# A change to a kernel

A Trainium2 kernel in raw Bass. Each change is traced through the code before it is run; then its result is given, and at the end why.

## The inputs

From the reference program:

~~~python
D_MODEL = 1024
BATCH = 1
SEQ = 256
DEPTH = 2
HEAD_DIM = 64
N_TOK_HEADS = 12
N_KV_HEADS = 3
GQA_GROUP = N_TOK_HEADS // N_KV_HEADS
N_MEM_HEADS = 4
N_MEM = 256
Q_W = N_TOK_HEADS * HEAD_DIM
KV_W = N_KV_HEADS * HEAD_DIM
QM_W = N_MEM_HEADS * HEAD_DIM
IN_W = Q_W + 2 * KV_W + QM_W
MIX_WIDTH = Q_W + QM_W
D_FF = -(-8 * D_MODEL // (3 * 256)) * 256
N_MIXERS = 3
BLOCK = 128
A_RADIUS = 128
C_GROUPS = ((128, 1), (512, 4), (2048, 16))
ROPE_THETA = 500000.0
ROPE_DIMS = HEAD_DIM // 4
AXIAL_THETA = 10000.0
GRID_W = 64
EPS = 1e-6
N_A = (DEPTH + 2) // N_MIXERS
N_B = (DEPTH + 1) // N_MIXERS
ATTN_SCALE = HEAD_DIM ** -0.5
Q_BLOCK = 128
D_FF_2 = 2816
NEG_BIG = -1e30
FORCE_SCORE = 1e9
A_HEADS = 6
A_Q_RANK = 192
A_KV_RANK = 128
A_NOPE = 64
A_ROPE = 32
A_V = 64
B_HEADS = 6
B_KV_GROUPS = 2
B_HPG = B_HEADS // B_KV_GROUPS
B_DH = 64
B_ROT = B_DH // 4
CMP_LEN = 32
CMP_STRIDE = 16
SLC_LEN = 64
SLC_TOPN = 16
WINDOW = 512
C_HEADS = 4
C_DH = 32
C_ROT = C_DH // 4
def setup_inputs(seed=0):
    out = dict(first_inputs(seed))
    for name, value in second_inputs(seed + 1).items():
        if name != "x":
            out[name + "_2"] = value
    return out
def setup_inputs(seed=0):
    import zlib
    import numpy as np
    out = dict(_drawn_inputs(seed))
    spreads = {}
    factors = {'mem_norm_g': 4.317,
     'attn_sink': 8.0,
     'qk_norm_g': 8.0,
     'g_ffn_pre': 2.711,
     'g_ffn_post': 3.699,
     'ffn1_norm_2': 8.0,
     'mix_norm_2': 7.398,
     'mla_q_norm_2': 8.0,
     'mla_kv_norm_2': 8.0,
     'nsa_pe_k_2': 8.0,
     'nsa_pe_v_2': 6.298,
     'nsa_phi_k1_2': 4.716,
     'nsa_phi_k2_2': 4.316,
     'diff_lq1_2': 8.0,
     'diff_lk1_2': 8.0,
     'diff_lq2_2': 8.0,
     'diff_lk2_2': 8.0,
     'diff_sub_norm_2': 55.524,
     'ffn2_norm_2': 8.0,
     'final_norm_2': 8.262}
    for name, (base, spread) in spreads.items():
        noise = np.random.default_rng([zlib.crc32(name.encode()), seed]).standard_normal(out[name].shape)
        drawn = base * np.exp(spread * noise) if base else spread * noise
        out[name] = jnp.asarray(drawn.astype(out[name].dtype))
    for name, factor in factors.items():
        out[name] = (out[name] * factor).astype(out[name].dtype)
    return out
~~~

## The kernel

This version passes the check below. Parts that the changes do not touch are left out, as marked.

~~~python
from contextlib import ExitStack
import concourse.bass as bass
from concourse import mybir
import numpy as np
F32 = mybir.dt.float32
F32R = mybir.dt.float32r
BF16 = mybir.dt.bfloat16
I32 = mybir.dt.int32
ALU = mybir.AluOpType
ACT = mybir.ActivationFunctionType
AX = mybir.AxisListType
P = 128
SEQ = 256
NT = SEQ // P
D = 1024
KC = D // P
DFF = 2816
NG = DFF // 256
UW = 2048
RING = 3
AHEAD = RING - 1
# ... lines 22 to 26 left out
W_IN1 = 1408
# ... lines 28 to 49 left out
C_ID, C_CM, C_RV, C_RP, C_AX, C_IF, C_UP, C_LO = np.cumsum([0, 128, 30, 2, 32, 128, 28, 128]).tolist()
# ... lines 51 to 74 left out
        self.name, self.sem, self.noted, self.n = name, sem, noted, 0
    def mark(self, key=None, by=1):
        self.n += by
        self.noted[self.name, key] = self.n
        return by
    def at(self, key):
        return self.noted.get((self.name, key), 1)
# ... lines 82 to 90 left out
        self.slot, self.sources, self.by, self.scale, self.rows = slot, sources, by, scale, rows
class Part:
# ... lines 93 to 100 left out
    def before(self, task):
# ... lines 102 to 171 left out
def build(nc, a, noted):
    with ExitStack() as ctx:
        room = [16512]
        def sb(name, cols, dt=F32, at=None):
# ... lines 176 to 187 left out
        gain = [sb(f"gain{s}", D) for s in range(2)]
        junk_at = room[0]
        junk = sb("junk", D)
# ... lines 191 to 193 left out
        sumsq, rstd = sb("sumsq", 96), sb("rstd", 96)
        half, half_rstd = sb("half", 96), sb("half_rstd", NT)
# ... lines 196 to 206 left out
        osum = sb("osum", NT * D)
# ... lines 208 to 220 left out
        memt = sb("memt", 2 * KC * SEQ, F32R)
# ... lines 222 to 246 left out
        pair = [ctx.enter_context(nc.psum_tensor(f"pair{i}", [P, 1024], F32)) for i in range(2)]
        bank = [pair[i // 2][:, 512 * (i % 2):512 * (i % 2 + 1)] for i in range(4)] + [
            ctx.enter_context(nc.psum_tensor(f"bank{i}", [P, 512], F32)) for i in range(4, 8)]
        G_B, U_B, ACC = pair[0], pair[1], bank[4:8]
        TURN = bank[0:4]
        S_B, PT_B, O_B, QT_B = pair, bank[4:6], bank[6], bank[7]
        x = x_at[:, :].rearrange("p (t n) -> p t n", t=NT)
        h = h_at[:, :].rearrange("p (t n) -> p t n", t=NT)
        osm = osum[:, :].rearrange("p (t n) -> p t n", t=NT)
        proj = proj_at[:, :].rearrange("p (t n) -> p t n", t=NT)
        ident = cst[:, C_ID:C_ID + P]
# ... lines 258 to 260 left out
        def xt_chunk(t, half):
            return half[:, t * P:(t + 1) * P]
# ... lines 263 to 265 left out
        def rows(w, first):
            return w[bass.ds(first, 256), :].rearrange("(m p) n -> p m n", p=P)
        def plan_projection(w, parts):
            for first, _ in parts:
                units.append(columns(w, first))
        WHOLE = [(c, 256) for c in range(0, D, 256)]
        ffns = []
        def plan_ffn(wg, wu, wd, last=False):
            ffns.append((len(units), wg, wu, wd, last))
            units.extend([None] * (3 * NG))
# ... lines 276 to 293 left out
        GAIN_USED = [("osum", 0), ("fsum", 0), ("osum", 1), ("fsum", 1)]
        def norm_column(j):
            return 64 + 2 * j
        def norm_of(f):
            return 3 + 4 * f if f < 2 else 9 + 3 * (f // 2 - 1) + 2 * (f % 2)
        def sem(name):
            return ctx.enter_context(nc.semaphore(name))
        def sig(name):
            return Signal(name, sem(name), noted)
        raw_landed = [sem(f"raw_landed{s}") for s in range(RING)]
        hi_ready, lo_ready, unit_used = sem("hi_ready"), sem("lo_ready"), sem("unit_used")
        gates_ready, silu_ready, hidden_ready, hidden_hi, hidden_lo, half_used = (
            sem(n) for n in ("gates_ready", "silu_ready", "hidden_ready", "hidden_hi", "hidden_lo",
# ... lines 307 to 312 stand in the diff
        layer_landed, phi_landed = sem("layer_landed"), sem("phi_landed")
        out_stored = sem("out_stored")
        squares, head_squares, rstd_ready = sig("squares"), sig("head_squares"), sig("rstd_ready")
        rows_ready, turned, turned_hi, turned_lo = (
            sig(n) for n in ("rows_ready", "turned", "turned_hi", "turned_lo"))
        proj_out, prep_ready, small_act = sig("proj_out"), sig("prep_ready"), sig("small_act")
# ... lines 319 to 328 left out
        def token_rows(src, t, col, width):
            if src == "proj":
                return proj[:, t, col:col + width]
            which, n = {"q96": (q96, A_H * A_DK), "k96": (k96, A_H * A_DK), "v6": (v6, A_H * HD)}[src]
# ... lines 333 to 337 left out
        def slot(i, first, last, lo=0, hi=SEQ):
            src, at = slot_home(i)
            return src[first:last, (i - at) * SEQ + lo:(i - at) * SEQ + hi]
        def window_bank(part, name):
            return bank[part.early.index(name) % 4] if name in part.early else QT_B
        def window_slots(w):
            src, first = slot_home(w.slot)
            at = (w.slot - first) * SEQ
            return src[0:w.rows, at:at + SEQ * len(w.sources)]
# ... lines 347 to 351 left out
        rstd_rows, rstd_diag = proj_at[:, 0:SEQ], junk[:, 0:SEQ]
# ... lines 353 to 372 left out
        def _(sp):
            sp.dma_start(cst[:, :], a["constants"][:, 0:C_W]).then_inc(consts_landed, 16)
            at = 0
            for src in gain_rows:
                n = src.shape[0]
                sp.dma_start(proj_at[at:at + n, 512:640], src).then_inc(rows_landed, 16)
                at += n
            sp.dma_start(h, a["mem"][0].rearrange("(t p) n -> p t n", p=P)).then_inc(mem_landed, 16)
            sp.dma_start(proj_at[:, 0:2 * P], a["constants"][:, C_UP:]).then_inc(consts_landed, 16)
            def load(u, src, i=0):
# ... lines 383 to 385 left out
                parts = src.shape[1]
# ... lines 387 to 390 left out
            while u < TOTAL:
                if u == 2:
                    sp.dma_start(x, a["x"][0].rearrange("(t p) n -> p t n", p=P)).then_inc(x_landed, 16)
# ... lines 394 to 402 left out
                load(u + 4, rows(wd, 0))
                with sp.Fori(0, 4) as i:
                    for j in range(2):
                        load(u + 5 + 3 * j, columns(wg, 512 * i + 256 * (j + 2)), i)
                        load(u + 6 + 3 * j, columns(wu, 512 * i + 256 * (j + 2)), i)
                        load(u + 7 + 3 * j, rows(wd, 512 * i + 256 * (j + 1)), i)
                load(u + 29, columns(wg, 256 * 10))
                load(u + 30, columns(wu, 256 * 10))
                load(u + 31, rows(wd, 256 * 9))
                load(u + 32, rows(wd, 256 * 10))
                u += 3 * NG
# ... lines 414 to 418 left out
        def _(pool):
            def zero(view, key):
                pool.memset(view, 0.0).then_inc(pool_order.sem, pool_order.mark(key))
            def load_gain(j):
                if j >= 2:
                    pool.wait_ge(prep_ready.sem, prep_ready.at(GAIN_USED[j - 2]))
                pool.dma_start(gain[j % 2][:, :], gains[j].partition_broadcast(P))\
                    .then_inc(gain_landed[j % 2], 16)
            def power(scales, key, source=squares):
                pool.wait_ge(source.sem, source.at(key))
                for lo, hi, n in scales:
                    pool.tensor_scalar(sumsq[:, lo:hi], sumsq[:, lo:hi], 1.0 / n, EPS, ALU.mult,
                                       ALU.add).then_inc(pool_order.sem, pool_order.mark())
                pool.wait_ge(pool_order.sem, pool_order.n)
                lo, hi = scales[0][0], scales[-1][1]
                pool.tensor_tensor(rstd[:, lo:hi], sumsq[:, lo:hi], half[:, lo:hi], ALU.pow)\
                    .then_inc(rstd_ready.sem, rstd_ready.mark(key))
            pool.memset(half[:, :], -0.5).then_inc(pool_order.sem, pool_order.mark())
# ... lines 437 to 441 left out
                           allow_slow_non_contiguous=True)\
                .then_inc(tables_landed, 16)
            load_gain(0)
            load_gain(1)
# ... lines 446 to 462 stand in the diff
                if l:
                    pool.wait_ge(turned_lo.sem, turned_lo.at(("o2", 0, 7)))
                else:
                    pool.wait_ge(prep_ready.sem, prep_ready.at(("rows", ("ffn1", 0), 3)))
                for dst, src in (
# ... lines 468 to 477 left out
                ):
                    pool.dma_start(dst, src).then_inc(layer_landed, 16)
                for w, which in enumerate("kv"):
                    for dst, src in (
# ... lines 482 to 486 left out
                    ):
                        pool.dma_start(dst, src).then_inc(phi_landed, 16)
# ... lines 489 to 491 left out
                norm(10 + 3 * l)
                power([(12, 14, A_QR), (14, 16, A_KVR)], ("latent", l))
                for c in (6, 7):
                    power([(4 * c - 8, 4 * c - 4, HD)], ("sub", l, c), head_squares)
                norm(11 + 3 * l)
            norm(15)
        @block.scalar
        def _(act):
            def split_hi(u, i=0):
                s = u % RING
                act.wait_ge(raw_landed[s], 16 * (u // RING + 1) + 32 * i)
                if u >= RING:
                    act.wait_ge(unit_used, u - RING + 1 + 6 * i)
                act.activation(w_hi[s][:, :], raw[s][:, :], ACT.Copy).then_inc(hi_ready, 1)
            def squares_of(src, j):
                for t in range(NT):
                    c = norm_column(j) + t
                    act.activation(junk[:, :], src[:, t, :], ACT.Square, accum_out=sumsq[:, c:c + 1])\
                       .then_inc(squares.sem, squares.mark(("norm", j)))
                    act.wait_ge(squares.sem, squares.n)
            def turn_hi(name, j, to=xt, used=None):
                for p in range(4):
                    act.wait_ge(turned.sem, turned.at((name, p)))
                    if used and p == 0:
                        act.wait_ge(unit_used, used)
                    for e in range(2):
                        c = 2 * p + e
# ... lines 519 to 525 stand in the diff
                    if u0 + k + AHEAD < TOTAL:
                        split_hi(u0 + k + AHEAD)
# ... lines 528 to 534 stand in the diff
                            act.wait_ge(head_squares.sem, head_squares.at(("qk", k - 3)))
                        for t in range(NT):
                            o = 512 * (k % 2) + 256 * t
                            act.activation(osum[:, o:o + 256], src[:, t, :], ACT.Square, scale=factor[t])\
                               .then_inc(small_act.sem, small_act.mark(("qk squares", k)))
                    for t in range(NT):
                        act.activation(proj[:, t, col:col + new], src[:, t, 256 - new:], ACT.Copy,
                                       scale=factor[t])\
                           .then_inc(proj_out.sem, proj_out.mark(("unit", u0 + k)))
                    if after and k in after:
                        after[k]()
            def out_projection(u0, norm=False):
# ... lines 547 to 558 stand in the diff
                base = NG * f
                def gate_cross_out(g, p):
                    act.wait_ge(unit_used, gate_done(u0, g))
                    act.activation(by_m(gate_sum[p]), cross_half(G_B), ACT.Copy).then_inc(gate_cross, 1)
                def group(g, p, first=False):
# ... lines 564 to 567 left out
                    act.wait_ge(unit_used, gate_done(u0, g) + 1)
# ... lines 569 to 591 left out
            def copy_windows(part, l, name):
                w = part.windows[name]
                act.wait_ge(heads_turned.sem, heads_turned.at((l, part is SECOND, name)))
                act.activation(window_slots(w), window_bank(part, name)[0:w.rows, 0:SEQ * len(w.sources)],
# ... lines 596 to 650 left out
            act.wait_ge(prep_ready.sem, prep_ready.at("gains_t"))
            turn_hi("mem", 0, memt)
            squares_of(h, 0)
            u = 0
            for l in range(2):
# ... lines 656 to 662 stand in the diff
                            4: lambda: copy_windows(part, l, "q 45")})
                u += 8
                attend(part, l)
                out_projection(u, True)
                u += 4
                turn_hi(("ffn", l), 3 + 4 * l)
                squares_of(x, 3 + 4 * l)
# ... lines 670 to 685 stand in the diff
            act.activation(cos2[:, :], angle[:, 56:112], ACT.Sin)\
               .then_inc(small_act.sem, small_act.mark("angles"))
            for l in range(2):
                turn_hi(("ffn1", l), 9 + 3 * l)
                squares_of(x, 9 + 3 * l)
                ffn(2 + 2 * l)
                u += 3 * NG
                turn_hi(("mix2", l), 10 + 3 * l)
                squares_of(x, 10 + 3 * l)
                def latent_squares():
                    act.wait_ge(proj_out.sem, proj_out.n)
                    for t in range(NT):
                        for o, (lo, hi) in ((12, (0, A_QR)), (14, (A_QR, A_QR + A_KVR))):
                            act.activation(junk[:, 512:512 + hi - lo], proj[:, t, lo:hi], ACT.Square,
                                           accum_out=sumsq[:, o + t:o + t + 1])\
                               .then_inc(squares.sem, squares.mark(("latent", l)))
                            act.wait_ge(squares.sem, squares.n)
# ... lines 703 to 706 left out
                def latent_queries():
                    for t in range(NT):
                        for b in range(2):
                            act.wait_ge(small_mm.sem, small_mm.at(("uq", l, t, b)))
                            act.activation(q96[:, t * 576 + 288 * b:t * 576 + 288 * (b + 1)],
                                           bank[2 * t + b][:, 0:288], ACT.Copy)\
                               .then_inc(small_act.sem, small_act.mark(("uq", l)))
                def gates():
                    act.wait_ge(proj_out.sem, proj_out.n)
# ... lines 716 to 718 left out
                def latent_keys():
                    k6 = k96[:, 0:576].rearrange("p (h w) -> p h w", h=A_H)
                    v3 = v6[:, 0:384].rearrange("p (h w) -> p h w", h=A_H)
                    for b in range(2):
                        act.wait_ge(small_mm.sem, small_mm.at(("ukv", l, 0, b)))
                        kv = bank[b][:, 0:384].rearrange("p (h w) -> p h w", h=3)
# ... lines 725 to 739 left out
                def back_out(c):
                    act.wait_ge(small_mm.sem, small_mm.at(("back", l, c)))
                    src = QT_B[:, 0:SEQ]
# ... lines 743 to 756 left out
                projection(u, UNITS2, 0, 1, 10 + 3 * l,
# ... lines 758 to 767 left out
                ffn(3 + 2 * l)
                u += 3 * NG
            act.wait_ge(prep_ready.sem, prep_ready.at(("rows", "final", 3)))
            squares_of(x, 15)
        @block.vector
        def _(dve):
            def link(ins, signal=dve_order, key=None):
                ins.then_inc(signal.sem, signal.mark(key))
                dve.wait_ge(signal.sem, signal.n)
            def split_lo(u, i=0):
                s = u % RING
                dve.wait_ge(hi_ready, u + 1 + 6 * i)
                dve.tensor_tensor(w_lo[s][:, :], raw[s][:, :], w_hi[s][:, :].bitcast(F32), ALU.subtract)\
                   .then_inc(lo_ready, 1)
            def turn_lo(name, j, to=xt):
                for p in range(4):
                    dve.wait_ge(turned_hi.sem, turned_hi.at((name, p)))
                    for e in range(2):
                        c = 2 * p + e
                        dve.scalar_tensor_tensor(lo_half(to, c), TURN[p][:, SEQ * e:SEQ * (e + 1)],
                                                 gain_t(j, c), hi_half(to, c).bitcast(F32), ALU.mult,
                                                 ALU.subtract)\
                           .then_inc(turned_lo.sem, turned_lo.mark((name, p)))
            def projection(u0, n, prepare=None):
                for k in range(n):
                    if u0 + k + AHEAD < TOTAL:
                        split_lo(u0 + k + AHEAD)
                    if prepare and k:
                        dve.wait_ge(proj_out.sem, proj_out.at(("unit", u0 + k - 1)))
                        prepare(k - 1)
# ... lines 798 to 817 stand in the diff
                def add_cross(g, p):
                    dve.wait_ge(gate_cross, base + g + 1)
                    dve.tensor_tensor(by_m(gate_sum[p]), main_half(G_B), by_m(gate_sum[p]), ALU.add)\
                       .then_inc(gate_summed, 1)
                def gates(g, p, first=False):
# ... lines 823 to 828 left out
                def group(g, p):
                    dve.wait_ge(up_cross, base + g + 1)
                    dve.tensor_tensor(by_m(up_sum[p]), main_half(U_B), by_m(up_sum[p]), ALU.add)\
                       .then_inc(up_summed, 1)
                    dve.wait_ge(silu_ready, base + g + 1)
                    dve.wait_ge(up_summed, base + g + 1)
# ... lines 835 to 839 left out
                n = norm_column(norm_of(f))
                dve.wait_ge(rstd_ready.sem, rstd_ready.at(("norm", norm_of(f))))
                for t in range(NT):
                    link(dve.tensor_scalar(rstd_diag[:, P * t:P * (t + 1)], ident, rstd[:, n + t:n + t + 1],
                                           None, ALU.mult), prep_ready, ("diagonal", f))
                link(dve.tensor_scalar(half_rstd[:, :], rstd[:, n:n + 2], 0.5, None, ALU.mult))
                split_lo(u0 + 2)
                add_cross(0, 0)
                split_lo(u0 + 3)
                dve.wait_ge(small_mm.sem, small_mm.at(("rstd rows", f)))
                link(dve.tensor_copy(rstd_rows, ACC[0][:, 0:SEQ]), prep_ready, ("rstd rows", f))
                gates(0, 0, True)
                group(0, 0)
                split_lo(u0 + 4)
                gates(1, 1)
                split_lo(u0 + 5)
                group(1, 1)
                split_lo(u0 + 6)
                with dve.Fori(0, 4) as i:
                    for j in range(2):
                        split_lo(u0 + 7 + 3 * j, i)
                        gates(2 * i + j + 2, j)
                        split_lo(u0 + 8 + 3 * j, i)
# ... lines 863 to 877 left out
            def attend(part, l, hooks={}):
                second = part is SECOND
                N = len(part.pairs)
                def maximum(n):
# ... lines 882 to 893 left out
                    if part is FIRST0 and pr.factor:
# ... lines 895 to 900 left out
                        dve.tensor_tensor(of_pair(sinkt, i), of_pair(negmax, n),
                                          sink[:, 2 * i:2 * i + 2].unsqueeze(2).to_broadcast([P, 2, NT]),
                                          ALU.add).then_inc(sink_shift.sem, sink_shift.mark(n))
# ... lines 904 to 1011 left out
            for l in range(2):
# ... lines 1013 to 1026 left out
                def rotate_heads(k):
# ... lines 1028 to 1032 left out
                    rotate(v[:, :, :, 0:8], v[:, :, :, 8:16], table(0), table(1), [P, NT, n, 8],
                           prep_ready, ("piece", l, k))
# ... lines 1035 to 1040 left out
                def sum_heads(k):
                    first = 24 + 8 * k
                    dve.wait_ge(small_act.sem, small_act.at(("qk squares", k)))
                    link(dve.tensor_reduce(sumsq[:, first:first + 8],
                                           osum[:, 512 * (k % 2):512 * (k % 2 + 1)]
                                           .rearrange("p (h d) -> p h d", d=HD), AX.X, ALU.add),
                         head_squares, ("qk", k - 1))
                def norm_heads(k):
# ... lines 1049 to 1053 left out
                    def steps(t):
                        qk = proj[:, t, col:col + HD * n].rearrange("p (h d) -> p h d", d=HD)
                        factor = rstd[:, first + 4 * t:first + 4 * t + n].unsqueeze(2)
# ... lines 1057 to 1060 left out
                        t1, t2 = (junk[:, o:o + m].rearrange("p (h s f) -> p h s f", h=n, s=2)
                                  for o in (256 * t, 256 * t + 128))
                        return [(qk, qk, factor.to_broadcast([P, n, HD]), ALU.mult),
                                (t1, x1, s1, ALU.mult), (t2, x2, s2, ALU.mult), (x1, x1, c1, ALU.mult),
                                (x1, x1, t2, ALU.subtract), (x2, x2, c2, ALU.mult), (x2, x2, t1, ALU.add)]
                    dve.wait_ge(rstd_ready.sem, rstd_ready.at(("qk", k - 1)))
                    pairs = list(zip(steps(0), steps(1)))
                    for i, pair in enumerate(pairs):
                        for out, in0, in1, op in pair:
# ... lines 1070 to 1074 left out
                            else:
                                dve.wait_ge(dve_order.sem, dve_order.n)
                                ins.then_inc(prep_ready.sem, prep_ready.mark(("piece", l, k)))
                part = (FIRST0, FIRST1)[l]
                projection(u + 2, 6, (prepare0, prepare1)[l])
# ... lines 1080 to 1111 stand in the diff
                        dve.wait_ge(unit_used, u)
                    else:
                        dve.wait_ge(half_used, f + 1)
                    for t in range(NT):
                        xs = x[:, t, 512 * b:512 * (b + 1)]
                        dve.scalar_tensor_tensor(xs, ACC[2 * t + b][:, :], half_rstd[:, t:t + 1], xs,
                                                 ALU.mult, ALU.add)\
                           .then_inc(prep_ready.sem, prep_ready.mark(("rows", following, 2 * b)))
                    prep_ready.mark(("rows", following, 2 * b + 1), 0)
            dve.wait_ge(small_act.sem, small_act.at("angles"))
            for l in range(2):
                lam_init = 0.8 - 0.6 * float(np.exp(-0.3 * l))
                turn_lo(("ffn1", l), 9 + 3 * l)
                ffn(2 + 2 * l)
                u += 3 * NG
                add_ffn(2 + 2 * l, ("mix2", l))
                turn_lo(("mix2", l), 10 + 3 * l)
# ... lines 1129 to 1136 left out
                def latents():
                    dve.wait_ge(rstd_ready.sem, rstd_ready.at(("latent", l)))
                    for t in range(NT):
                        for o, (lo, hi) in ((12, (0, A_QR)), (14, (A_QR, A_QR + A_KVR))):
                            link(dve.scalar_tensor_tensor(proj[:, t, lo:hi], proj[:, t, lo:hi],
                                                          rstd[:, o + t:o + t + 1], small[:, lo:hi],
                                                          ALU.mult, ALU.mult), prep_ready, ("latent", l))
                    rope(proj[:, :, A_QR + A_KVR:B0], 1, A_ROPE, 0, 16)
                def latents_out():
                    dve.wait_ge(small_mm.sem, small_mm.at(("latent", l)))
                    link(dve.tensor_copy(lat_t[:, 0:256], bank[2][:, 0:256]))
                    link(dve.tensor_copy(lat_t[0:HD, 256:512], bank[2][0:HD, 256:512]))
                    link(dve.tensor_copy(lat_t[:, 512:768], bank[3][:, 0:256]), prep_ready, ("lat_t", l))
                k6 = k96[:, :].rearrange("p (t h w) -> p t h w", t=NT, h=A_H)
                def latent_keys():
                    for t in range(1, NT):
                        for b in range(2):
                            dve.wait_ge(small_mm.sem, small_mm.at(("ukv", l, t, b)))
                            kv = bank[2 * t + b][:, 0:384].rearrange("p (h w) -> p h w", h=3)
# ... lines 1156 to 1249 left out
                def diff_norm(c):
                    dve.wait_ge(rstd_ready.sem, rstd_ready.at(("sub", l, c)))
# ... lines 1252 to 1293 left out
                projection(u, 9, prepare)
                u += 9
                attend(SECOND, l, hooks)
                for k in range(4):
                    split_lo(u + k + AHEAD)
                    dve.wait_ge(unit_used, u + k + 1)
                    xs = x[:, :, 256 * k:256 * (k + 1)]
                    link(dve.tensor_tensor(xs, ACC[k][:, :].rearrange("p (t n) -> p t n", t=NT), xs, ALU.add),
                         prep_ready, ("rows", ("ffn2", l), k))
                u += 4
                turn_lo(("ffn2", l), 11 + 3 * l)
                ffn(3 + 2 * l)
                u += 3 * NG
                add_ffn(3 + 2 * l, "final" if l else ("ffn1", 1))
            n = norm_column(15)
            dve.wait_ge(rstd_ready.sem, rstd_ready.at(("norm", 15)))
            dve.wait_ge(gain_landed[0], 48)
            for t in range(NT):
                dve.scalar_tensor_tensor(h[:, t, :], x[:, t, :], rstd[:, n + t:n + t + 1], gain[0][:, :],
# ... lines 1313 to 1315 left out
        def _(pe):
            def turn_piece(name, p, src=x, landed=None):
                if landed:
                    pe.wait_ge(landed, 16)
                else:
                    pe.wait_ge(prep_ready.sem, prep_ready.at(("rows", name, p)))
                if name == ("mix", 0):
                    pe.wait_ge(turned_lo.sem, turned_lo.at(("mem", p)))
                for e in range(2):
                    for t in range(NT):
                        c = 2 * p + e
# ... lines 1327 to 1332 stand in the diff
            def three(out, hi, lo, w_h, w_l, first, last):
                pe.matmul(out, hi, w_h, start=first, stop=False)
# ... lines 1335 to 1341 stand in the diff
                    if before and k in before:
                        before[k]()
                    pe.wait_ge(lo_ready, u0 + k + 1)
                    if seq + k >= 4:
                        pe.wait_ge(proj_out.sem, proj_out.at(("unit", u0 + k - 4)))
                    for t in range(NT):
                        for c in order:
                            if chunks and k == 0 and t == 0:
# ... lines 1350 to 1359 stand in the diff
                base = NG * f
                def wide(u, i, out, first=False):
                    s = u % RING
                    pe.wait_ge(lo_ready, u + 1 + 6 * i)
                    w = [v[s][:, :].rearrange("p (c n) -> p c n", c=KC) for v in (w_hi, w_lo)]
                    for m in range(2):
                        for c in range(KC):
                            if first and m == 0 and c % 2 == 0:
                                pe.wait_ge(turned_lo.sem, turned_lo.at((pieces, c // 2)))
                            cols = slice(P * m, P * (m + 1))
                            pe.matmul(out[:, 512 * m:512 * (m + 1)], w[0][:, c, cols],
                                      xt[:, 2 * SEQ * c:2 * SEQ * (c + 1)], start=(c == 0), stop=False)
                            last = pe.matmul(out[:, 512 * m + SEQ:512 * (m + 1)], w[1][:, c, cols],
                                             hi_half(xt, c), start=False, stop=(c == KC - 1))
                    return last
                def gate_up(u, i, g):
                    pe.wait_ge(gate_summed, base + g)
                    wide(u, i, G_B).then_inc(unit_used, 1)
                    pe.wait_ge(up_summed, base + g)
                    wide(u + 1, i, U_B).then_inc(unit_used, 1)
                def down(u, i, g, p, first, last_group):
# ... lines 1381 to 1388 stand in the diff
                                             hid_lo[p][:, lo:lo + P],
# ... lines 1390 to 1396 stand in the diff
                wide(u0 + 1, 0, U_B).then_inc(unit_used, 1)
                pe.wait_ge(prep_ready.sem, prep_ready.at(("diagonal", f)))
                pe.matmul(ACC[0][:, 0:SEQ], ones[:, :], rstd_diag, start=True, stop=True)\
                  .then_inc(small_mm.sem, small_mm.mark(("rstd rows", f)))
                gate_up(u0 + 2, 0, 1)
                pe.wait_ge(prep_ready.sem, prep_ready.at(("rstd rows", f)))
# ... lines 1403 to 1410 left out
            def bank_free(part, l, task):
                prev = part.before(task)
# ... lines 1413 to 1423 left out
            def turn_windows(part, l, name, ready=()):
# ... lines 1425 to 1433 left out
                for m, (src, col) in enumerate(w.sources):
                    for t in range(NT):
                        out = window_bank(part, name)[:, SEQ * m + P * t:SEQ * m + P * (t + 1)]
                        last = pe.transpose(out[0:w.rows, :], token_rows(src, t, col, w.rows), ident)
                last.then_inc(heads_turned.sem, heads_turned.mark((l, part is SECOND, name)))
            def attend(part, l, task_of, ready, last_unit):
# ... lines 1440 to 1468 left out
                def turn_probs(n):
                    kind = part.pairs[n].kind
                    if n == 0:
                        pe.wait_ge(proj_out.sem, proj_out.at(("unit", last_unit)))
# ... lines 1473 to 1482 left out
                def values(n):
# ... lines 1484 to 1502 left out
                    for t in range(NT):
                        first = P * t if pr.kind == CAUSAL else 0
                        for u, unit in enumerate(pr.units):
                            src, col = unit.value
                            last = pe.matmul(o[u][:, first:SEQ], token_rows(src, t, col, HD),
# ... lines 1508 to 1528 left out
            pe.transpose(ACC[3][:, 0:88], proj_at[0:88, 512:640], ident[0:88, 0:88])\
              .then_inc(small_mm.sem, small_mm.mark("gains_t"))
            turn("mem", h, mem_landed)
            pe.wait_ge(prep_ready.sem, prep_ready.at("gains_t"))
# ... lines 1533 to 1542 stand in the diff
                def windows(*names):
                    ready = {"mem q": (proj_out, ("unit", u + 2)), "mem k": (proj_out, ("unit", u)),
                             "k 01": (prep_ready, ("piece", l, 2)), "k 12": (prep_ready, ("piece", l, 1)),
                             "q 45": (prep_ready, ("piece", l, 2))}
                    for name in names:
                        turn_windows(part, l, name, [ready[name]])
                projection(u + 2, 6, 4, seq=2, pieces=("mix", l),
                           before={2: lambda: windows("mem q", "mem k"), 4: lambda: windows("k 12"),
                                   5: lambda: windows("k 01", "q 45")})
# ... lines 1552 to 1564 stand in the diff
                def latents():
                    pe.wait_ge(prep_ready.sem, prep_ready.at(("latent", l)))
                    for t in range(NT):
                        pe.transpose(bank[2][:, P * t:P * (t + 1)], proj[:, t, 0:P], ident)
                        pe.transpose(bank[2][0:HD, 256 + P * t:256 + P * (t + 1)], proj[:, t, P:A_QR], ident)
                        last = pe.transpose(bank[3][:, P * t:P * (t + 1)], proj[:, t, A_QR:A_QR + A_KVR], ident)
                    last.then_inc(small_mm.sem, small_mm.mark(("latent", l)))
                def latent_queries():
                    pe.wait_ge(prep_ready.sem, prep_ready.at(("lat_t", l)))
                    pe.wait_ge(layer_landed, 160 * (l + 1))
                    for t in range(NT):
                        for b in range(2):
                            o = bank[2 * t + b][:, 0:288]
# ... lines 1578 to 1582 left out
                def latent_keys():
                    pe.wait_ge(small_act.sem, small_act.at(("uq", l)))
                    for t in range(NT):
                        for b in range(2):
                            pe.matmul(bank[2 * t + b][:, 0:384], lat_t[:, 512 + P * t:512 + P * (t + 1)],
# ... lines 1588 to 1596 left out
                def task_of(task):
# ... lines 1598 to 1600 left out
                    if name == "pe":
                        pe.wait_ge(phi_landed, 96 * (l + 1))
                        pe.wait_ge(proj_out.sem, proj_out.at(("unit", u - 1)))
                        for w in range(2):
                            last = pe.transpose(out[:, 16 * w:16 * (w + 1)], pe_rows[0:16, P * w:P * (w + 1)],
                                                ident[0:16, 0:16])
# ... lines 1607 to 1652 left out
                projection(u, 9, 1, pieces=("mix2", l),
                           before={4: latents, 5: latent_queries, 6: latent_keys,
# ... lines 1655 to 1660 left out
                projection(u, 4, 0, chunks=("o2", l),
                           before={k: lambda k=k: turn_piece(("ffn2", l), k - 2) for k in (2, 3)})
# ... lines 1663 to 1688 left out
~~~

## The check

Each version is built for the chip and then run in the instruction-level simulator with its race detector on. The run must end, and the outputs must be finite and agree with the reference within bounds. A version can fail by a data race, a semaphore race, a deadlock, NaN or inf, wrong values, a read of memory that it has not written, or a refusal by the build. The simulator fills memory that was never written with NaN and refuses most reads of bytes that still belong to an earlier tile. The race detector takes semaphore waits and drains, with what follows from them, as order. Queue order serves between TensorE's matmuls and transposes, except in the row-tile case below; on another engine it does not order a compute instruction's write after an earlier compute instruction's read, whatever the distance. It also counts as data races, when nothing orders them, two engines on one PSUM bank and 32-partition quadrant, reads included; two matmuls from different row tiles of one tiling mode into one bank and quadrant; and two Pool instructions in which different Q7 cores both read or both write the same 16 partitions, the cores being counted from each operand's start partition. A wait on an engine's compute instruction covers its earlier compute instructions. Most reads of SBUF or PSUM bytes last written under another tensor's name are refused, padding included.

## Change 1, to the kernel above

~~~diff
--- before.py
+++ after.py
@@ -307,6 +307,7 @@
                              "half_used"))
         gate_cross, up_cross, gate_summed, up_summed = (
             sem(n) for n in ("gate_cross", "up_cross", "gate_summed", "up_summed"))
+        o_half = sem("o_half")
         consts_landed, rows_landed, tables_landed, x_landed, mem_landed = (
             sem(n) for n in ("consts_landed", "rows_landed", "tables_landed", "x_landed", "mem_landed"))
         gain_landed = [sem(f"gain_landed{s}") for s in range(2)]
@@ -446,17 +447,21 @@
             def norm(j, source=squares):
                 c = norm_column(j)
                 power([(c, c + 2, D)], ("norm", j), source)
+            def norm_halves(j):
+                c = norm_column(j)
+                for t in range(NT):
+                    power([(c + t, c + t + 1, D)], ("norm", j, t), head_squares)
             norm(0)
             for l in range(2):
                 norm(1 + 4 * l)
                 if l == 1:
                     for piece in range(4):
                         power([(32 + 8 * piece, 40 + 8 * piece, HD)], ("qk", piece), head_squares)
-                norm(2 + 4 * l, head_squares)
+                norm_halves(2 + 4 * l)
                 if l:
                     load_gain(3)
                 norm(3 + 4 * l)
-                norm(4 + 4 * l, head_squares)
+                norm_halves(4 + 4 * l)
                 load_gain(2 + 2 * l)
             for l in range(2):
                 norm(9 + 3 * l)
@@ -519,7 +524,7 @@
                         act.activation(hi_half(to, c), TURN[p][:, SEQ * e:SEQ * (e + 1)], ACT.Copy,
                                        scale=gain_t(j, c))\
                            .then_inc(turned_hi.sem, turned_hi.mark((name, p)))
-            def projection(u0, parts, col0, k0, j, after=None):
+            def projection(u0, parts, col0, k0, j, after=None, home=None):
                 n = norm_column(j)
                 factor = [rstd[:, n + t:n + t + 1] for t in range(NT)]
                 for k, (first, new) in enumerate(parts):
@@ -528,7 +533,7 @@
                     act.wait_ge(unit_used, u0 + k + 1)
                     if k == 0:
                         act.wait_ge(rstd_ready.sem, rstd_ready.at(("norm", j)))
-                    src = ACC[(k0 + k) % 4][:, :].rearrange("p (t n) -> p t n", t=NT)
+                    src = (home[k] if home else ACC[(k0 + k) % 4])[:, :].rearrange("p (t n) -> p t n", t=NT)
                     col = col0 + first + 256 - new
                     if l == 1 and k in QK_PIECES and parts is UNITS1:
                         if k > 2:
@@ -547,12 +552,15 @@
                 for k in range(4):
                     split_hi(u0 + k + AHEAD)
                     if norm:
-                        act.wait_ge(unit_used, u0 + k + 1)
                         for t in range(NT):
+                            if k == 3 and t == 0:
+                                act.wait_ge(o_half, l + 1)
+                            else:
+                                act.wait_ge(unit_used, u0 + k + 1)
                             c = 16 + 4 * t + k
                             act.activation(junk[:, 0:256], ACC[k][:, 256 * t:256 * (t + 1)], ACT.Square,
                                            accum_out=sumsq[:, c:c + 1])\
-                               .then_inc(squares.sem, squares.mark(("piece", l, k)))
+                               .then_inc(squares.sem, squares.mark(("piece", l, k, t)))
                             act.wait_ge(squares.sem, squares.n)
             def ffn(f):
                 u0, _, _, _, last = ffns[f]
@@ -656,7 +664,8 @@
                 def turn_x():
                     turn_hi(("mix", l), 1 + 4 * l)
                     squares_of(x, 1 + 4 * l)
-                projection(u, ((0, 256), (256, 256)), W_IN1, 2, 0, {0: turn_x})
+                projection(u, ((0, 256), (256, 256)), W_IN1, 2, 0, {0: turn_x},
+                           [ACC[2] if l == 0 else bank[3], ACC[3]])
                 part = (FIRST0, FIRST1)[l]
                 projection(u + 2, UNITS1, 0, 4, 1 + 4 * l,
                            {1: lambda: copy_windows(part, l, "mem q"), 3: lambda: copy_windows(part, l, "k 12"),
@@ -670,16 +679,16 @@
                 ffn(l)
                 u += 3 * NG
                 n = norm_column(3 + 4 * l)
-                for b in range(2):
-                    if b:
+                for t in range(NT):
+                    if t:
                         act.wait_ge(unit_used, u)
                     else:
                         act.wait_ge(half_used, l + 1)
-                    for t in range(NT):
+                    for b in range(2):
                         c = 16 + 2 * t + b
                         act.activation(junk[:, 256:768], ACC[2 * t + b][:, :], ACT.Square,
                                        scale=rstd[:, n + t:n + t + 1], accum_out=sumsq[:, c:c + 1])\
-                           .then_inc(squares.sem, squares.mark(("half", l, b)))
+                           .then_inc(squares.sem, squares.mark(("half", l, t, b)))
                         act.wait_ge(squares.sem, squares.n)
             act.wait_ge(prep_ready.sem, prep_ready.at("angles"))
             act.activation(sin2[:, :], angle[:, 0:56], ACT.Sin).then_inc(small_act.sem, small_act.mark())
@@ -798,20 +807,19 @@
                 if prepare:
                     dve.wait_ge(proj_out.sem, proj_out.at(("unit", u0 + n - 1)))
                     prepare(n - 1)
-            def sum_squares(parts, j):
+            def sum_squares(parts, j, t):
                 n = norm_column(j)
-                link(dve.tensor_reduce(sumsq[:, n:n + 2],
-                                       sumsq[:, 16:16 + 2 * parts].rearrange("p (t k) -> p t k", t=NT), AX.X,
-                                       ALU.add), head_squares, ("norm", j))
-            def add_norm(j, following):
-                dve.wait_ge(rstd_ready.sem, rstd_ready.at(("norm", j)))
+                link(dve.tensor_reduce(sumsq[:, n + t:n + t + 1],
+                                       sumsq[:, 16 + parts * t:16 + parts * (t + 1)], AX.X, ALU.add),
+                     head_squares, ("norm", j, t))
+            def add_norm(j, following, t):
+                dve.wait_ge(rstd_ready.sem, rstd_ready.at(("norm", j, t)))
                 n = norm_column(j)
                 for p in range(4):
-                    for t in range(NT):
-                        xs = x[:, t, 256 * p:256 * (p + 1)]
-                        dve.scalar_tensor_tensor(xs, osm[:, t, 256 * p:256 * (p + 1)],
-                                                 rstd[:, n + t:n + t + 1], xs, ALU.mult, ALU.add)\
-                           .then_inc(prep_ready.sem, prep_ready.mark(("rows", following, p)))
+                    xs = x[:, t, 256 * p:256 * (p + 1)]
+                    dve.scalar_tensor_tensor(xs, osm[:, t, 256 * p:256 * (p + 1)],
+                                             rstd[:, n + t:n + t + 1], xs, ALU.mult, ALU.add)\
+                       .then_inc(prep_ready.sem, prep_ready.mark(("rows", following, p, t)))
             def ffn(f):
                 u0, _, _, _, last = ffns[f]
                 base = NG * f
@@ -1080,32 +1088,43 @@
                 u += 8
                 attend(part, l, {(0, "end"): [lambda: norm_heads(4)]} if l else {})
                 dve.wait_ge(gain_landed[0], 16 * (l + 1))
-                for k in range(4):
+                for k in range(3):
                     split_lo(u + k + AHEAD)
-                    dve.wait_ge(squares.sem, squares.at(("piece", l, k)))
-                    if k == 3:
-                        sum_squares(4, 2 + 4 * l)
+                    dve.wait_ge(squares.sem, squares.at(("piece", l, k, 1)))
                     link(dve.tensor_tensor(osm[:, :, 256 * k:256 * (k + 1)],
                                            ACC[k][:, :].rearrange("p (t n) -> p t n", t=NT),
                                            gain[0][:, 256 * k:256 * (k + 1)].unsqueeze(1)
                                            .to_broadcast([P, NT, 256]), ALU.mult), prep_ready, ("osum", l))
+                for t in range(NT):
+                    dve.wait_ge(squares.sem, squares.at(("piece", l, 3, t)))
+                    sum_squares(4, 2 + 4 * l, t)
+                    link(dve.tensor_tensor(osm[:, t, 768:1024], ACC[3][:, 256 * t:256 * (t + 1)],
+                                           gain[0][:, 768:1024], ALU.mult), prep_ready, ("osum", l))
+                    add_norm(2 + 4 * l, ("ffn", l), t)
+                turn_lo(("ffn", l), 3 + 4 * l)
+                split_lo(u + 3 + AHEAD)
                 u += 4
-                add_norm(2 + 4 * l, ("ffn", l))
-                turn_lo(("ffn", l), 3 + 4 * l)
                 ffn(l)
                 u += 3 * NG
                 n = norm_column(3 + 4 * l)
                 dve.wait_ge(gain_landed[1], 16 * (l + 1))
-                for b in range(2):
-                    dve.wait_ge(squares.sem, squares.at(("half", l, b)))
-                    if b:
-                        sum_squares(2, 4 + 4 * l)
-                    for t in range(NT):
-                        cols = slice(512 * b, 512 * (b + 1))
-                        link(dve.scalar_tensor_tensor(osm[:, t, cols], ACC[2 * t + b][:, :],
-                                                      rstd[:, n + t:n + t + 1], gain[1][:, cols], ALU.mult,
-                                                      ALU.mult), prep_ready, ("fsum", l))
-                add_norm(4 + 4 * l, ("mix", 1) if l == 0 else ("ffn1", 0))
+                following = ("mix", 1) if l == 0 else ("ffn1", 0)
+                def scaled(t, b):
+                    cols = slice(512 * b, 512 * (b + 1))
+                    link(dve.scalar_tensor_tensor(osm[:, t, cols], ACC[2 * t + b][:, :],
+                                                  rstd[:, n + t:n + t + 1], gain[1][:, cols], ALU.mult,
+                                                  ALU.mult), prep_ready, ("fsum", l))
+                dve.wait_ge(squares.sem, squares.at(("half", l, 0, 0)))
+                scaled(0, 0)
+                dve.wait_ge(squares.sem, squares.at(("half", l, 0, 1)))
+                sum_squares(2, 4 + 4 * l, 0)
+                scaled(0, 1)
+                add_norm(4 + 4 * l, following, 0)
+                dve.wait_ge(squares.sem, squares.at(("half", l, 1, 1)))
+                sum_squares(2, 4 + 4 * l, 1)
+                scaled(1, 0)
+                scaled(1, 1)
+                add_norm(4 + 4 * l, following, 1)
             def add_ffn(f, following):
                 for b in range(2):
                     if b:
@@ -1327,6 +1346,18 @@
                         last = pe.transpose(TURN[p][:, SEQ * e + P * t:SEQ * e + P * (t + 1)],
                                             src[:, t, P * c:P * (c + 1)], ident)
                 last.then_inc(turned.sem, turned.mark((name, p)))
+            def turn_halves(name, freed=None):
+                for t in range(NT):
+                    for p in range(4):
+                        pe.wait_ge(prep_ready.sem, prep_ready.at(("rows", name, p, t)))
+                        if freed and t == 0 and p == 3:
+                            pe.wait_ge(proj_out.sem, proj_out.at(freed))
+                        for e in range(2):
+                            c = 2 * p + e
+                            last = pe.transpose(TURN[p][:, SEQ * e + P * t:SEQ * e + P * (t + 1)],
+                                                x[:, t, P * c:P * (c + 1)], ident)
+                        if t:
+                            last.then_inc(turned.sem, turned.mark((name, p)))
             def turn(name, src=x, landed=None):
                 for p in range(4):
                     turn_piece(name, p, src, landed)
@@ -1335,7 +1366,7 @@
                 pe.matmul(out, lo, w_h, start=False, stop=False)
                 return pe.matmul(out, hi, w_l, start=False, stop=last)
             def projection(u0, n, k0, src=xt, seq=0, chunks=None, pieces=None,
-                           before=None):
+                           before=None, banks=None, half=None):
                 order = {None: range(KC), "o": ORDER1, "o2": ORDER2}[chunks and chunks[0]]
                 for k in range(n):
                     s = (u0 + k) % RING
@@ -1350,10 +1381,12 @@
                                 pe.wait_ge(turned_lo.sem, turned_lo.at((*chunks, c)))
                             if pieces and k == 0 and t == 0 and c % 2 == 0:
                                 pe.wait_ge(turned_lo.sem, turned_lo.at((pieces, c // 2)))
-                            last = three(ACC[(k0 + k) % 4][:, 256 * t:256 * (t + 1)],
+                            last = three((banks or ACC)[(k0 + k) % 4][:, 256 * t:256 * (t + 1)],
                                          xt_chunk(t, hi_half(src, c)), xt_chunk(t, lo_half(src, c)),
                                          w_hi[s][:, 256 * c:256 * (c + 1)], w_lo[s][:, 256 * c:256 * (c + 1)],
                                          c == order[0], c == order[-1])
+                        if half and k == n - 1 and t == 0:
+                            last.then_inc(half, 1)
                     last.then_inc(unit_used, 1)
             def ffn(f, pieces):
                 u0 = ffns[f][0]
@@ -1381,8 +1414,9 @@
                     s = u % RING
                     pe.wait_ge(lo_ready, u + 1 + 6 * i)
                     pe.wait_ge(hidden_lo, base + g + 1)
-                    for b in range(2):
-                        for t in range(NT):
+                    for i1 in range(2):
+                        for i2 in range(NT):
+                            t, b = (i1, i2) if last_group and f < 2 else (i2, i1)
                             for m in range(2):
                                 lo = SEQ * m + P * t
                                 last = three(ACC[2 * t + b][:, :], hid_hi[p][:, lo:lo + P],
@@ -1390,7 +1424,7 @@
                                              w_hi[s][:, D * m + 512 * b:D * m + 512 * (b + 1)],
                                              w_lo[s][:, D * m + 512 * b:D * m + 512 * (b + 1)],
                                              first and m == 0, last_group and m == 1)
-                        if last_group and b == 0:
+                        if last_group and i1 == 0:
                             last.then_inc(half_used, 1)
                     last.then_inc(unit_used, 1)
                 wide(u0, 0, G_B, True).then_inc(unit_used, 1)
@@ -1533,10 +1567,15 @@
             pe.wait_ge(pool_order.sem, pool_order.at("ones"))
             u = 0
             for l in range(2):
-                if l:
+                if l == 0:
+                    projection(u, 2, 2, memt, pieces="mem",
+                               before={1: lambda: turn(("mix", l), x, x_landed)})
+                else:
+                    pe.wait_ge(up_summed, NG)
+                    projection(u, 1, 3, memt, banks=bank[0:4])
+                    turn_halves(("mix", l), ("unit", u))
                     pe.wait_ge(prep_ready.sem, prep_ready.at(("fsum", l - 1)))
-                projection(u, 2, 2, memt, pieces="mem" if l == 0 else None,
-                           before={1: lambda: turn(("mix", l), x, None if l else x_landed)})
+                    projection(u + 1, 1, 3, memt)
                 part = (FIRST0, FIRST1)[l]
                 if l == 0:
                     pe.wait_ge(prep_ready.sem, prep_ready.at("consts"))
@@ -1552,13 +1591,16 @@
                 u += 8
                 attend(part, l, None, {"q 01": [(prep_ready, ("piece", l, 3)), (proj_out, ("unit", u - 1))],
                                        "q 23": [(prep_ready, ("piece", l, 4))]}, u - 1)
-                projection(u, 4, 0, chunks=("o", l))
+                projection(u, 4, 0, chunks=("o", l), half=o_half)
                 u += 4
-                turn(("ffn", l))
+                turn_halves(("ffn", l))
                 ffn(l, ("ffn", l))
                 u += 3 * NG
             for l in range(2):
-                turn(("ffn1", l))
+                if l:
+                    turn(("ffn1", l))
+                else:
+                    turn_halves(("ffn1", l))
                 ffn(2 + 2 * l, ("ffn1", l))
                 u += 3 * NG
                 turn(("mix2", l))
~~~

### Trace

1. The hunks, in order.
- New semaphore `o_half`.
- Pool: `norm_halves` replaces `norm(2 + 4 * l, head_squares)` and `norm(4 + 4 * l, head_squares)`; one `sumsq`/`rstd` column per t.
- ACT `projection`: argument `home` names the source bank.
- ACT `out_projection`: waits per t; for k == 3, t == 0 it waits `o_half`; marks gain t.
- ACT memory projection: home is `ACC[2]` or `bank[3]`, then `ACC[3]`.
- ACT FFN squares: loops swapped, t outside.
- DVE `sum_squares`, `add_norm`: one t each; "rows" keys gain t.
- DVE layer body: piece 3 per t, `split_lo(u + 3 + AHEAD)` moved after `turn_lo`, FFN evacuation per t.
- PE `turn_halves`: transposes per t into TURN (banks 0 to 3).
- PE `projection`: `banks`, and `half`, which increments after t == 0 of the last unit.
- PE `down`: loop order swapped in the last group for f < 2.
- PE layer body: at l = 1 the first memory unit goes to `bank[3]` before the transposes, the second after `fsum`; `half=o_half`; `turn_halves` for "ffn", "mix" 1, "ffn1" 0.

2. Changed keys. `at` returns 1 for a key never marked. "rows" for ("ffn", l), ("mix", 1) and ("ffn1", 0) now has four parts. Pool still asks `prep_ready.at(("rows", ("ffn1", 0), 3))`, a key that no printed line marks any more, so that wait falls to 1. Does a DMA then run early over live bytes? Just before it on Pool stands `norm(9 + 3 * l)`, which waits `squares` at ("norm", 9). ACT marks that in `squares_of(x, 9)`, after `turn_hi(("ffn1", 0), 9)`, which waits `turned` for p = 3. PE marks that only after waiting for rows (3, 1), the last mark of `add_norm`. The old order still holds through this chain.

3. Pool halves. For j = 2, t = 0 the column is 68, for t = 1 it is 69. `power` waits `head_squares` at ("norm", 2, t), which `sum_squares` marks after writing exactly that column. The `pool_order` wait sits between the scale and the pow. DVE reads `rstd` after `rstd_ready` at ("norm", j, t). Could Pool and DVE wait on each other? DVE needs norm t = 0 before it sums t = 1, and Pool serves t = 0 first. `load_gain(2)` follows both halves of norms 2 and 4 and waits for ("osum", 0), long since marked. No cycle.

4. Reduce columns. ACT writes `c = 16 + 4 * t + k`: t = 0 gives 16 to 19, t = 1 gives 20 to 23. DVE reads `16 + parts * t` up to `16 + parts * (t + 1)`, the same columns. With parts = 2: 16, 17 and then 18, 19, matching `16 + 2 * t + b`. Both operands are in SBUF. The indices agree.

5. PE, output projection, l = 0. `projection(u, 4, 0, chunks=("o", l), half=o_half)` uses `ACC[(k0 + k) % 4][:, 256 * t:256 * (t + 1)]`. First trip k = 0: bank 4. Middle trip k = 2: bank 6. Last trip k = 3: bank 7, columns 0 to 255 for t = 0 and 256 to 511 for t = 1. A bank here is one [P, 512] fp32 tensor, 2 KiB per partition, so both halves are the same physical bank on all four quadrants. `if half and k == n - 1 and t == 0: last.then_inc(half, 1)` raises `o_half` to 1 when the t = 0 matmuls of k = 3 complete. The loop goes straight on to t = 1: 8 chunks times 3 matmuls into bank 7.

6. ACT at the same point. For k = 3, t = 0 it executes `act.wait_ge(o_half, l + 1)`, here 1, then `act.activation(junk[:, 0:256], ACC[k][:, 256 * t:256 * (t + 1)], ACT.Square, ...)`, a read of bank 7, columns 0 to 255. Does anything hold PE's t = 1 matmuls until that read is done? Between t = 0 and t = 1 PE's only waits are under `k == 0 and t == 0`, and k is 3 here. Does anything hold ACT until t = 1 is done? `unit_used` at `u0 + 4` would, but the new branch takes `o_half` in its place. ACT's preceding wait is inside `split_hi(u0 + 3 + 2)`, `unit_used >= u0 + 3`, which shows only units through k = 2 finished. So nothing orders an ACT read of bank 7 against PE writes of bank 7 in the same quadrants. Disjoint columns do not help: the Trainium skill's PSUM page says collisions go by bank and 32-partition quadrant, whichever bytes are touched, and the check counts exactly that as a data race.

7. DVE in the same stretch. It waits `squares.at(("piece", l, 3, 0))`, sums, and then reads `ACC[3][:, 256 * t:256 * (t + 1)]` at t = 0. That depends only on the ACT read above, so it is also unordered with PE's t = 1 writes. Further, ACT at t = 1 reads bank 7 after `unit_used`, with nothing against DVE's t = 0 read of bank 7: two readers on one bank, also counted. Pieces 0 to 2 are clean: DVE waits for (k, 1), after both ACT reads.

8. FFN evacuation. In the last group for f < 2, i1 = 0 is t = 0 with b = 0, 1: banks 4 and 5; then `half_used`; t = 1 goes to banks 6 and 7. ACT reads 4 and 5 after `half_used`, while PE writes 6 and 7. DVE takes bank 4 after squares (0, 0) while ACT is on bank 5, then bank 5 after (0, 1). For t = 1 DVE waits (1, 1) before either bank. This split falls on bank borders and closes, unlike that of step 5.

9. Layer 1 start. `projection(u, 1, 3, memt, banks=bank[0:4])` writes bank 3, part of U_B. `pe.wait_ge(up_summed, NG)` with 11 groups means DVE's last read of U_B is done, and DVE had waited for `up_cross` at that group. Its gate reads of G_B come earlier in the same group. `turn_halves` waits `proj_out` for ("unit", u) before writing TURN[3], which is bank 3 again, so ACT's copy is ahead. The second unit goes to bank 7 after ("fsum", 0). ACT reads `home` = [bank 3, bank 7], the same places. At l = 0, k0 = 2 gives banks 6 and 7, as `home` says.

10. Moved `split_lo(u + 3 + AHEAD)`. It makes FFN unit u0 + 1, needed by PE only at `wide(u0 + 1, ...)`. `turn_lo` before it needs PE's transposes, which follow the output projection, whose four units are already split by the k = 1 trip. No cycle. `turn_halves` marks `turned` at t = 1 only, after both halves of each bank, so ACT does not read a TURN bank while PE still writes it.

11. Weighing. The half-bank handoff on bank 7 is met first, in layer 0's output projection. PE's 24 matmuls of t = 1 start right after the increment that releases ACT, so an overlap is to be expected, and no wait exists in either direction. DVE's reads of the same bank come next. No deadlock, key fault or stale read was found elsewhere. The forecast is a PSUM bank conflict reported as a data race.

Verdict before the run: it fails with a data race (chance of passing: 4 in 100).

### Result

The version failed with a data race.

~~~text
PsumBankConflict: PSUM bank conflict (core 0): Activation READ(bank7) and the earlier PE WRITE(bank7) both use PSUM bank 7, partitions 0-31, and nothing orders them: the earlier instruction is PE instruction #784 and engine Activation is only synchronized with PE instructions through #765.
Prior Instruction I-6127 :  PE Matmult out=[dt.float32@bank7_set+256:[[512, 128], [1, 256]]] in=[dt.float32r@w_hi2_54_set+512:[[2048, 128], [1, 256]], dt.float32r@xt_60_set+1152:[[4096, 128], [1, 128]]] start_tensor_calc=False stop_tensor_calc=False tile_size=(128, 128) tile_position=(0, 0) 
Current Instruction I-1107 : ACT Activation wait:S[o_half]>=1 out=[dt.float32@junk_63_set:[[1024, 128], [1, 256]], dt.float32@sumsq_68_set+19:[[96, 128], [1, 1]]] in=[dt.float32@bank7_set:[[512, 128], [1, 256]], 0, 1, 0] func=ActivationFunctionType.Square  update:S[squares]++1
~~~

## Trying a fix

Step 6 found this: the Activation waiting `o_half` >= 1 reads bank7, columns 0 to 255, against the PE Matmult at bank7+256, PE #784, while only #765 is ordered. The t = 1 half needs its own bank; `ACC[0]`, once evacuated, also cures step 7.

~~~diff
--- before.py
+++ after.py
@@ -559,5 +559,6 @@
                                 act.wait_ge(unit_used, u0 + k + 1)
                             c = 16 + 4 * t + k
-                            act.activation(junk[:, 0:256], ACC[k][:, 256 * t:256 * (t + 1)], ACT.Square,
+                            act.activation(junk[:, 0:256],
+                                           ACC[0 if k + t == 4 else k][:, 256 * t:256 * (t + 1)], ACT.Square,
                                            accum_out=sumsq[:, c:c + 1])\
                                .then_inc(squares.sem, squares.mark(("piece", l, k, t)))
@@ -1095,9 +1096,9 @@
                                            ACC[k][:, :].rearrange("p (t n) -> p t n", t=NT),
                                            gain[0][:, 256 * k:256 * (k + 1)].unsqueeze(1)
-                                           .to_broadcast([P, NT, 256]), ALU.mult), prep_ready, ("osum", l))
+                                           .to_broadcast([P, NT, 256]), ALU.mult), prep_ready, ("osum", l, k))
                 for t in range(NT):
                     dve.wait_ge(squares.sem, squares.at(("piece", l, 3, t)))
                     sum_squares(4, 2 + 4 * l, t)
-                    link(dve.tensor_tensor(osm[:, t, 768:1024], ACC[3][:, 256 * t:256 * (t + 1)],
+                    link(dve.tensor_tensor(osm[:, t, 768:1024], ACC[0 if t else 3][:, 256 * t:256 * (t + 1)],
                                            gain[0][:, 768:1024], ALU.mult), prep_ready, ("osum", l))
                     add_norm(2 + 4 * l, ("ffn", l), t)
@@ -1377,4 +1378,7 @@
                         pe.wait_ge(proj_out.sem, proj_out.at(("unit", u0 + k - 4)))
                     for t in range(NT):
+                        spare = 1 if half and k == n - 1 and t else 0
+                        if spare:
+                            pe.wait_ge(prep_ready.sem, prep_ready.at(("osum", chunks[1], 0)))
                         for c in order:
                             if chunks and k == 0 and t == 0:
@@ -1382,5 +1386,5 @@
                             if pieces and k == 0 and t == 0 and c % 2 == 0:
                                 pe.wait_ge(turned_lo.sem, turned_lo.at((pieces, c // 2)))
-                            last = three((banks or ACC)[(k0 + k) % 4][:, 256 * t:256 * (t + 1)],
+                            last = three((banks or ACC)[(k0 + k + spare) % 4][:, 256 * t:256 * (t + 1)],
                                          xt_chunk(t, hi_half(src, c)), xt_chunk(t, lo_half(src, c)),
                                          w_hi[s][:, 256 * c:256 * (c + 1)], w_lo[s][:, 256 * c:256 * (c + 1)],
~~~

Bank 7 then holds only t = 0, and bank 4 takes t = 1 after DVE's k = 0 evacuation, itself behind both ACT squares. That evacuation needs only unit 0, so PE's new wait closes no cycle. The next writer of bank 4, the "rstd rows" matmul, follows DVE's diagonal and so both reads. `("osum", l)` keeps its last mark. The remaining risk is a second fault in the FFN split or the layer 1 start that the first one hid. Chance of passing: 82 in 100.

The patched version passed the check.

The pass confirms that separate banks for the two halves, with PE waiting for `("osum", l, 0)`, clear the reported conflict; no hunk was tested alone, and the patched version was not run on a chip. It cures the fault. PE's t = 1 half cannot precede DVE's k = 0 evacuation. That evacuation does not need "only unit 0": `dve.wait_ge(gain_landed[0], 16 * (l + 1))` and `split_lo(u + k + AHEAD)` at k = 0 also precede it. Neither waits for PE's t = 1 half, so there is still no cycle. Waiting for `unit_used` and (3, 1) instead would lose the early release.

## Why change 1 failed

The deciding rule is that two engines on one bank and 32-partition quadrant conflict even at disjoint columns; it comes from the check and the Trainium skill's PSUM page. Before the change, `act.wait_ge(unit_used, u0 + k + 1)` held ACT until the whole unit was done.

The fault is real on a chip wherever the two accesses overlap in time: that page measured TensorE writes against ScalarE reads giving `PSUM_COLLISION` and mostly wrong read data. This kernel on a chip: not run.

The trace in hindsight. The forecast before the run was right, and by the reported cause. Steps 5 and 6 decided it, and they hold. The message fits the count of 24, since #784 is the nineteenth PE instruction after #765.

Step 7's second fault, on DVE's t = 0 read of bank 7, is likely real, but no message names it. The patched version lacks it, since PE's t = 1 writes and ACT's t = 1 read now use bank 4. The pass also supports steps 2 to 4 and 8 to 10 in the simulator. Step 9's account of the gate reads of `G_B` leaned partly on left-out lines of `gates`.

To carry over. When a semaphore is added to release a consumer after part of a matmul output, check that the part released and the part still being written lie in different PSUM banks or quadrants, or that a wait orders the read and the write; disjoint columns of one bank are not enough.
